# A change to a kernel

A Trainium2 kernel in raw Bass. Each change is traced through the code before it is run; then its result is given, and at the end why.

## The inputs

From the reference program:

~~~python
D_MODEL = 2048
BATCH = 1
SEQ = 512
DEPTH = 1
D_PLE = 256
RMS_EPS = 1e-6
POOL_WINDOWS = (2, 4, 8, 16)
N_POOL_GROUPS = 4
POOL_GROUP_DIM = 128
D_POOL = N_POOL_GROUPS * POOL_GROUP_DIM
N_HEADS = 12
QK_NOPE_DIM = 128
QK_ROPE_DIM = 64
QK_HEAD_DIM = QK_NOPE_DIM + QK_ROPE_DIM
V_HEAD_DIM = 128
Q_LORA_RANK = 512
KV_LORA_RANK = 512
D_ATTN = N_HEADS * V_HEAD_DIM
ROPE_THETA = 10000.0
Q_BLOCK = 128
D_MIX = D_POOL + D_ATTN
D_IN = D_POOL + Q_LORA_RANK + KV_LORA_RANK + QK_ROPE_DIM
PEER_HEADS = 8
PEER_N_KEYS = 128
PEER_N_EXPERTS = PEER_N_KEYS * PEER_N_KEYS
PEER_TOPK = 16
PEER_HALF_DIM = 128
PEER_QUERY_DIM = 2 * PEER_HALF_DIM
PEER_TOKEN_CHUNK = 128
PEER_V_SCALE = 0.5
kernel_name = "hymba_pool_mla_peer_block"
_drawn_inputs = setup_inputs
def setup_inputs(seed: int = 0) -> dict:
    key = jax.random.key(seed)
    ks = jax.random.split(key, 24)
    f32 = jnp.float32
    nrm = lambda k, shape, sc: jax.random.normal(k, shape, f32) * sc
    gain = lambda k, shape: 1.0 + 0.02 * jax.random.normal(k, shape, f32)
    L = DEPTH
    return {
        "x": jax.random.normal(ks[0], (BATCH, SEQ, D_MODEL), f32),
        "p": jax.random.normal(ks[1], (DEPTH, BATCH, SEQ, D_PLE), f32),
        "positions": jnp.broadcast_to(jnp.arange(SEQ, dtype=jnp.int32), (BATCH, SEQ)),
        "mix_norm_g": gain(ks[2], (L, D_MODEL)),
        "w_in": nrm(ks[3], (L, D_MODEL, D_IN), D_MODEL ** -0.5),
        "pool_w": nrm(ks[4], (L, N_POOL_GROUPS, POOL_GROUP_DIM, POOL_GROUP_DIM), POOL_GROUP_DIM ** -0.5),
        "pool_scale": gain(ks[5], (L, D_POOL)),
        "q_norm_g": gain(ks[6], (L, Q_LORA_RANK)),
        "w_uq": nrm(ks[7], (L, Q_LORA_RANK, N_HEADS * QK_HEAD_DIM), Q_LORA_RANK ** -0.5),
        "kv_norm_g": gain(ks[8], (L, KV_LORA_RANK)),
        "w_ukv": nrm(ks[9], (L, KV_LORA_RANK, N_HEADS * (QK_NOPE_DIM + V_HEAD_DIM)), KV_LORA_RANK ** -0.5),
        "w_o": nrm(ks[10], (L, D_MIX, D_MODEL), D_MIX ** -0.5),
        "ffn_norm_g": gain(ks[11], (L, D_MODEL)),
        "peer_wq": nrm(ks[12], (L, D_MODEL, PEER_HEADS * PEER_QUERY_DIM), D_MODEL ** -0.5),
        "peer_sub_keys": nrm(ks[13], (L, PEER_HEADS, 2, PEER_N_KEYS, PEER_HALF_DIM), PEER_HALF_DIM ** -0.5),
        "peer_u": nrm(ks[14], (L, PEER_N_EXPERTS, D_MODEL), D_MODEL ** -0.5),
        "peer_v": nrm(ks[15], (L, PEER_N_EXPERTS, D_MODEL), PEER_V_SCALE),
        "ple_norm_g": gain(ks[16], (L, D_MODEL)),
        "ple_w_gate": nrm(ks[17], (L, D_MODEL, D_MODEL), D_MODEL ** -0.5),
        "ple_w_proj": nrm(ks[18], (L, D_PLE, D_MODEL), D_PLE ** -0.5),
        "final_norm_g": gain(ks[19], (D_MODEL,)),
    }
def setup_inputs(seed=0):
    import zlib
    import numpy as np
    out = dict(_drawn_inputs(seed))
    spreads = {}
    factors = {'pool_scale': 18.488,
     'q_norm_g': 5.738,
     'kv_norm_g': 4.477,
     'ple_norm_g': 64.0,
     'final_norm_g': 8.472,
     'ffn_norm_g': 5.907}
    for name, (base, spread) in spreads.items():
        noise = np.random.default_rng([zlib.crc32(name.encode()), seed]).standard_normal(out[name].shape)
        drawn = base * np.exp(spread * noise) if base else spread * noise
        out[name] = __import__('jax').numpy.asarray(drawn.astype(out[name].dtype))
    for name, factor in factors.items():
        out[name] = (out[name] * factor).astype(out[name].dtype)
    return out
~~~

## The kernel

This version passes the check below. Parts that the changes do not touch are left out, as marked.

~~~python
from contextlib import ExitStack
import concourse.bass as bass
import numpy as np
from concourse import mybir
F32 = mybir.dt.float32
F32R = mybir.dt.float32r
BF16 = mybir.dt.bfloat16
U32 = mybir.dt.uint32
I32 = mybir.dt.int32
ALU = mybir.AluOpType
ACT = mybir.ActivationFunctionType
AX = mybir.AxisListType
P = 128
T = 512
D = 2048
DC = D // P
TC = T // P
EPS = 1e-6
HEADS = 12
LC = 512 // P
QK = 192
SCALE = QK ** -0.5
WINDOWS = (2, 4, 8, 16)
PH = 8
TOPK = 16
NK = 128
HK = PH * TOPK
D_PLE = 256
U_IN = 0
N_IN = 13
U_HEAD = U_IN + N_IN
U_WO = U_HEAD + HEADS
U_WQ = U_WO + DC
U_PEER = U_WQ + 2 * PH
GROUP = 4
N_GROUPS = NK // GROUP
N_PEER = 2 * NK
U_PROJ = U_PEER + N_PEER
U_GATE = U_PROJ + 2
N_UNITS = U_GATE + DC
C_IDENT, C_IOTA, C_MASK, C_DUP = 0, 128, 256, 384
C_GAIN = 512
G_MIX, G_FFN, G_PLE, G_FIN, G_Q, G_KV, G_POOL = (C_GAIN + o for o in (0, 16, 32, 48, 64, 68, 72))
N_GAIN = 76
TB = 32
N_TB = T // TB
OH = 8
def build_block(nc, x_t, p_t, positions, gains, consts, rope_cols, pool_inv, w_in, pool_w, w_head,
                w_o, w_q, keys, u_t, v, w_proj, w_gate, out_t):
    ctx = ExitStack()
    with ctx:
        base = (nc.sbuf_base + 63) // 64 * 64
        g_dram = nc.dram_tensor("gate_matrix", (N_TB, P, NK, TB), F32, kind="Internal").ap()
        def at(name, offset, shape, dtype=F32):
            return nc.alloc_sbuf_tensor_at(name, shape, dtype, offset=base + offset)
        K = 1024
# ... lines 57 to 59 left out
        h_at, one, two, rest = 40 * K, 72 * K, 136 * K, 200 * K
        h = at("h", h_at, [P, DC, T])
        x1_hi = at("x1_hi", one, [P, DC, T], F32R)
        x1_lo = at("x1_lo", one + 32 * K, [P, DC, T], F32R)
        x2_hi = at("x2_hi", two, [P, DC, T], F32R)
        x2_lo = at("x2_lo", two + 32 * K, [P, DC, T], F32R)
# ... lines 66 to 76 left out
        rinv = at("rinv", rest + 3 * K, [P, T])
# ... lines 78 to 120 left out
        hk_t = [at(f"hk_t{i}", one + 2 * K * i, [P, T]) for i in range(3)]
        one_i = [at(f"one_i{i}", one + (6 + 4 * i) * K, [P, OH, NK]) for i in range(2)]
        one_g = [at(f"one_g{i}", one + (14 + 4 * i) * K, [P, OH, NK]) for i in range(2)]
        one_j = [at(f"one_j{i}", one + (22 + 4 * i) * K, [P, OH, NK]) for i in range(2)]
        g_blk = [at(f"g_blk{i}", one + (30 + 16 * i) * K, [P, NK, TB]) for i in range(2)]
        a_hi = [at(f"a_hi{i}", one + 2 * K * i, [P, T], F32R) for i in range(5)]
        a_lo = [at(f"a_lo{i}", one + (10 + 2 * i) * K, [P, T], F32R) for i in range(5)]
        g_tile = [at(f"g_tile{i}", one + (20 + 8 * i) * K, [P, N_TB, GROUP, TB]) for i in range(2)]
        h_s = at("h_s", one + 36 * K, [P, T])
        h_g = at("h_g", one + 38 * K, [P, T])
        h_a = at("h_a", one + 40 * K, [P, T])
        pt = at("pt", one + 44 * K, [P, 2, T])
# ... lines 133 to 138 left out
        bank = [ctx.enter_context(nc.psum_tensor(f"bank{i}", [P, T], F32)) for i in range(8)]
        def sem(name):
            return ctx.enter_context(nc.semaphore(name))
# ... lines 142 to 144 left out
        weights_used = sem("weights_used")
# ... lines 146 to 150 left out
        x1_ready = sem("x1_ready")
# ... lines 152 to 194 left out
        picked_ready = sem("picked_ready")
        gate_in = sem("gate_in")
        gate_exp = sem("gate_exp")
        hk_turned = sem("hk_turned")
        hk_ready = sem("hk_ready")
        oh_i = sem("oh_i")
        oh_g = sem("oh_g")
        oh_j = sem("oh_j")
        g_done = sem("g_done")
        g_out = sem("g_out")
        g_stored = [sem(f"g_stored{i}") for i in range(2)]
        g_in = [sem(f"g_in{i}") for i in range(2)]
        e_scaled, e_gelu, e_gated, e_hi, e_ready = (
            sem(f"e_{n}") for n in ("scaled", "gelu", "gated", "hi", "ready"))
# ... lines 209 to 212 left out
        x3_hi_ready, x3_ready, h3_sq = (sem(f"x3_{n}") for n in ("hi", "ready", "sq"))
# ... lines 214 to 218 left out
        PER_TOPK = 20
        ROPE_STEPS = 11
        ACC = DC + 1
        def a_slot(m, par):
            return m if m or not par else GROUP
        def chunk(tensor, n):
            if isinstance(n, int):
                return tensor[:, n, :]
            return tensor[:, bass.ds(n, 1), :].rearrange("p a t -> p (a t)")
        def peer_unit(g, k):
            return U_PEER + 1 + 8 * g + k
        def peer_slot(k):
            return (U_PEER + 1 + k) % 2
        block = ctx.enter_context(nc.Block())
        @block.sync
        def _(sp):
            def load_unit(u, halves):
                for s in range(2):
                    if not isinstance(u, int) or u > 0:
                        sp.wait_ge(lo_ready, 2 * u - 1 + s)
                    dst, src = halves(s)
                    sp.dma_start(dst, src).then_inc(raw_loaded[s], 16)
            def packed(w, n):
                return lambda s: (raw[s][:, :, :], w[n, :, 8 * s:8 * s + 8, :])
            def v_part(g, quarter):
                vr = v.rearrange("(g m e) (q c) -> g q e m c", g=N_GROUPS, m=GROUP, q=4)
                return lambda s: (raw[s][:, :, :].rearrange("p (m c) e -> p m (c e)", m=2),
                                  vr[g, quarter, :, 2 * s:2 * s + 2, :])
# ... lines 247 to 269 left out
            load_unit(U_WQ, packed(w_q, 0))
            sp.wait_ge(weights_used, U_WQ)
            sp.dma_start(k_all[:, :, :], keys).then_inc(keys_in, 16)
            with sp.Fori(1, 2 * PH) as n:
                load_unit(n + U_WQ, packed(w_q, n))
            load_unit(U_PEER, packed(u_t, 0))
            load_unit(U_PEER + 1, packed(u_t, 1))
            with sp.Fori(0, N_TB // 2) as b2:
                for s in range(2):
                    sp.wait_ge(g_out, (TB // OH) * 2 * (2 * b2 + s + 1))
                    sp.dma_start(g_dram[2 * b2 + s], g_blk[s][:, :, :]).then_inc(g_stored[s], 16)
            for s in range(2):
                sp.wait_ge(g_stored[s], 16 * (N_TB // 2))
            def load_g(g, par):
                sp.dma_start(g_tile[par][:, :, :, :],
                             g_dram[:, :, bass.ds(g * GROUP, GROUP), :].rearrange("b j i t -> j b i t")
                             ).then_inc(g_in[par], 16)
            def peer_group(g, par, first=False, last=False):
                for m in range(1, GROUP):
                    if not (first and m == 1):
                        load_unit(peer_unit(g, m - 1), packed(u_t, g * GROUP + m))
                if not last:
                    if not first:
                        sp.wait_ge(e_gated, GROUP * g)
                    load_g(g + 1, 1 - par)
                    load_unit(peer_unit(g, 3), packed(u_t, (g + 1) * GROUP))
                for q in range(4):
                    load_unit(peer_unit(g, 4 + q - (1 if last else 0)), v_part(g, q))
            load_g(0, 0)
            sp.dma_start(pt[:, :, :], p_t).then_inc(p_in, 16)
            peer_group(0, 0, first=True)
# ... lines 301 to 315 left out
        def _(pe):
# ... lines 317 to 319 left out
                return pe.matmul(out, w_lo[slot][:, blk, :], m_hi, start=False, stop=last)
            def half_in(u, s):
                pe.wait_ge(lo_ready, 2 * u + 1 + s)
            def unit(u, slot, out, x_hi, x_lo):
                for b in range(16):
                    if b % 8 == 0:
                        half_in(u, b // 8)
                    mm = passes(out[:, :], b, slot, x_hi[:, b, :], x_lo[:, b, :], b == 0, b == 15)
                mm.then_inc(weights_used, 1)
            def in_unit(u, slot):
                if not isinstance(u, int) or u >= 2:
                    pe.wait_ge(in_out, u - 1)
                unit(u, slot, bank[slot], x1_hi, x1_lo)
            pe.wait_ge(x1_ready, DC)
            in_unit(0, 0)
            pe.wait_ge(pool_step, DC - 1)
            pe.matmul(bank[7][:, :], ones[:, :], x_acc[:, :], start=True, stop=True).then_inc(stat_sum, 1)
            with pe.Fori(0, 2) as i:
# ... lines 338 to 440 left out
            def key_scores(n, k):
                pe.wait_ge(q_ready, n + 1)
                for t in range(TC):
                    mm = pe.matmul(bank[2 + k][:, t * P:(t + 1) * P], q_f[k][:, t * P:(t + 1) * P],
                                   chunk(k_all, n), start=True, stop=True)
                mm.then_inc(s_done, 1)
# ... lines 447 to 450 left out
            unit(U_WQ + 1, (U_WQ + 1) % 2, bank[1], x2_hi, x2_lo)
            pe.wait_ge(keys_in, 16)
            key_scores(0, 0)
            def query_head(hd):
                for k in range(2):
                    n = 2 * hd + k
                    pe.wait_ge(q_ready, n - 1)
                    unit(n + U_WQ, (U_WQ + k) % 2, bank[k], x2_hi, x2_lo)
                    if not isinstance(n, int) or n > 2:
                        pe.wait_ge(s_ready, n - 2)
                    key_scores(n - 1, (k + 1) % 2)
            query_head(1)
            with pe.Fori(2, PH) as hd:
                query_head(hd)
            pe.wait_ge(s_ready, 2 * PH - 2)
            key_scores(2 * PH - 1, 1)
            pe.wait_ge(topk_step, PER_TOPK * PH)
            pe.wait_ge(s_ready, 2 * PH)
            for i in range(3):
                for t in range(TC):
                    mm = pe.transpose(bank[2 + i][:, t * P:(t + 1) * P],
                                      sel[i][:, t, :, :].rearrange("p h k -> p (h k)"), ident[:, :])
                mm.then_inc(hk_turned, 1)
            def g_group(q, s, first=False):
                pe.wait_ge(oh_g, q + 1)
                pe.wait_ge(oh_j, q + 1)
                for half in range(2):
                    out = bank[6 + half]
                    if not first:
                        pe.wait_ge(g_out, 2 * q - 1 + half)
                    for t in range(4):
                        o = 4 * half + t
                        mm = pe.matmul(out[:, t * P:(t + 1) * P], one_j[s][:, o, :], one_g[s][:, o, :],
                                       start=True, stop=True)
                    mm.then_inc(g_done, 1)
            g_group(0, 0, first=True)
            g_group(1, 1)
            with pe.Fori(1, T // OH // 2) as q2:
                for s in range(2):
                    g_group(2 * q2 + s, s)
            def first_product(j, u, slot, b, first=False):
                if not first:
                    pe.wait_ge(e_scaled, j - 1)
                unit(u, slot, bank[b], x2_hi, x2_lo)
            def second_product(g, par, q, u, slot, first=False):
                if q == 0:
                    pe.wait_ge(e_ready, GROUP * g + GROUP)
                half_in(u, 0)
                half_in(u, 1)
                for c in range(4):
                    if not (first and q == 0):
                        pe.wait_ge(v_added, 16 * g + 4 * q - 3 + c)
                    for m in range(GROUP):
                        a = a_slot(m, par)
                        mm = passes(bank[2 + c][:, :], 4 * m + c, slot, a_hi[a][:, :], a_lo[a][:, :],
                                    m == 0, m == GROUP - 1)
                    mm.then_inc(v_done if c < 3 else weights_used, 1)
            def peer_group(g, par, first=False, last=False):
                for m in range(1, GROUP):
                    first_product(g * GROUP + m, peer_unit(g, m - 1), peer_slot(m - 1), m % 2, first and m == 1)
                if not last:
                    first_product((g + 1) * GROUP, peer_unit(g, 3), peer_slot(3), 0)
                for q in range(4):
                    k = 4 + q - (1 if last else 0)
                    second_product(g, par, q, peer_unit(g, k), peer_slot(k), first)
            first_product(0, U_PEER, U_PEER % 2, 0, first=True)
            peer_group(0, 0, first=True)
            peer_group(1, 1)
            with pe.Fori(1, N_GROUPS // 2 - 1) as g2:
# ... lines 520 to 547 left out
        def _(act):
            def hi(u, slot, halves=(0, 1)):
                for s in halves:
                    act.wait_ge(raw_loaded[s], 16 * u + 16)
                    if s == 0 and not (isinstance(u, int) and u < 2):
                        act.wait_ge(weights_used, u - 1)
                    act.activation(w_hi[slot][:, 8 * s:8 * s + 8, :], raw[s][:, :, :], ACT.Copy)\
                       .then_inc(hi_ready, 1)
            def alone():
                act.wait_ge(small_in, 16)
# ... lines 558 to 651 left out
            def score_out(n, k):
                act.wait_ge(s_done, n + 1)
                act.activation(s_f[k][:, :, :].rearrange("p t n -> p (t n)"), bank[2 + k][:, :], ACT.Copy)\
                   .then_inc(s_ready, 1)
            def gates(hd):
                act.wait_ge(gate_in, hd + 1)
                act.activation(b_exp[:, :, :], b_exp[:, :, :], ACT.Exp).then_inc(gate_exp, 1)
            hi(U_WQ + 1, (U_WQ + 1) % 2)
            std(3, rinv)
            hi(U_WQ + 2, (U_WQ + 2) % 2)
            score_out(0, 0)
            with act.Fori(1, PH) as i:
                hi(2 * i + U_WQ + 1, (U_WQ + 1) % 2)
                score_out(2 * i - 1, 1)
                hi(2 * i + U_WQ + 2, (U_WQ + 2) % 2)
                gates(i - 1)
                score_out(2 * i, 0)
            score_out(2 * PH - 1, 1)
            gates(PH - 1)
            for i in range(3):
                act.wait_ge(hk_turned, i + 1)
                act.activation(hk_t[i][:, :], bank[2 + i][:, :], ACT.Copy).then_inc(hk_ready, 1)
            def g_evict(blk2, s, q):
                for half in range(2):
                    act.wait_ge(g_done, 2 * ((TB // OH) * (2 * blk2 + s) + q) + half + 1)
                    t0 = OH * q + 4 * half
                    act.activation(g_blk[s][:, :, t0:t0 + 4].rearrange("p i t -> p t i"),
                                   bank[6 + half][:, :].rearrange("p (t i) -> p t i", i=NK), ACT.Copy)\
                       .then_inc(g_out, 1)
            for s in range(2):
                for q in range(TB // OH):
                    g_evict(0, s, q)
            with act.Fori(1, N_TB // 2) as b2:
                for s in range(2):
                    act.wait_ge(g_stored[s], 16 * b2)
                    for q in range(TB // OH):
                        g_evict(b2, s, q)
            def activate(j, a):
                act.wait_ge(e_scaled, j + 1)
                act.activation(h_g[:, :], h_s[:, :], ACT.Gelu_apprx_tanh).then_inc(e_gelu, 1)
                act.wait_ge(e_gated, j + 1)
                act.activation(a_hi[a][:, :], h_a[:, :], ACT.Copy).then_inc(e_hi, 1)
# ... lines 694 to 698 left out
                    act.wait_ge(acc_step, ACC + c)
                act.activation(bank[6 + c % 2][:, :], h[:, c, :], ACT.Square).then_inc(h3_sq, 1)
            def peer_group(g, par, last=False):
                for m in range(1, GROUP):
                    hi(peer_unit(g, m), peer_slot(m))
                    activate(g * GROUP + m, a_slot(m, par))
                if not last:
                    hi(peer_unit(g, 4), peer_slot(4))
                    activate((g + 1) * GROUP, a_slot(0, 1 - par))
                for q in range(4):
                    k = 5 + q - (1 if last else 0)
                    hi(peer_unit(g, k), peer_slot(k))
                    if last:
                        for c in range(4 * q, 4 * q + 4):
                            third_hi(c)
            for s in range(2):
                act.wait_ge(g_stored[s], 16 * (N_TB // 2))
            act.wait_ge(p_in, 16)
            for c in range(2):
                act.activation(pt_hi[:, c, :], pt[:, c, :], ACT.Copy).then_inc(p_hi, 1)
            hi(U_PEER + 1, peer_slot(0))
            activate(0, a_slot(0, 0))
            with act.Fori(0, N_GROUPS // 2 - 1) as g2:
                peer_group(2 * g2, 0)
# ... lines 723 to 751 left out
        def _(dve):
            def lo(u, slot, halves=(0, 1)):
                for s in halves:
                    dve.wait_ge(hi_ready, 2 * u + s + 1)
                    dve.tensor_tensor(w_lo[slot][:, 8 * s:8 * s + 8, :], raw[s][:, :, :],
                                      w_hi[slot][:, 8 * s:8 * s + 8, :].bitcast(F32), ALU.subtract)\
                       .then_inc(lo_ready, 1)
# ... lines 759 to 902 left out
            def step_by_step(done):
                k = [0]
                def step(ins, max_next=False):
                    k[0] += 1
                    ins.then_inc(topk_step, 1)
                    if max_next:
                        before_max(topk_step, done + k[0])
                    else:
                        dve.wait_ge(topk_step, done + k[0])
                return step, k
            def query_out(n, k):
                dve.wait_ge(weights_used, n + U_WQ + 1)
                dve.tensor_tensor(q_f[k][:, :], bank[k][:, :], rinv[:, :], ALU.mult).then_inc(q_ready, 1)
            LOWEST = -3.0e38
            def top16(step, values, index, src, cut, n):
# ... lines 918 to 930 left out
            def half_topk(step, n, p):
                before_max(s_ready, n + 1)
                top16(step, t_v[p], t_i[p], s_f[p], s_cut, NK)
                step(dve.tensor_copy(t_if[p][:, :, :], t_i[p][:, :, :]))
            def pair_topk(step, hd):
                step(dve.tensor_tensor(cand[:, :, :, :],
                                       t_v[0][:, :, :].unsqueeze(3).to_broadcast([P, TC, TOPK, TOPK]),
                                       t_v[1][:, :, :].unsqueeze(2).to_broadcast([P, TC, TOPK, TOPK]), ALU.add),
                     max_next=True)
                top16(step, b_v, b_pos, cand[:, :, :, :].rearrange("p t a b -> p t (a b)"), cand_cut, TOPK * TOPK)
                dve.tensor_tensor(b_exp[:, :, :], b_v[:, :, :], b_v[:, :, 0:1].to_broadcast([P, TC, TOPK]),
                                  ALU.subtract).then_inc(gate_in, 1)
                flat = b_pos[:, :, :].rearrange("p t k -> p (t k)")
                dve.tensor_scalar(pos_hl[0][:, :], flat, 4, None, ALU.logical_shift_right)
# ... lines 945 to 960 left out
                    ins = dve.tensor_reduce(chosen(p), picked[p][:, :, :].rearrange("p (t k) m -> p t k m", t=TC),
                                            AX.X, ALU.add)
                step(ins)
            def topk_head(hd, between=None):
                step, k = step_by_step(PER_TOPK * hd)
                half_topk(step, 2 * hd, 0)
                if between:
                    between()
                half_topk(step, 2 * hd + 1, 1)
                pair_topk(step, hd)
                assert k[0] == PER_TOPK
            lo(U_WQ + 1, (U_WQ + 1) % 2)
            inverse(3, rinv, D)
            query_out(0, 0)
            lo(U_WQ + 2, (U_WQ + 2) % 2)
            query_out(1, 1)
            with dve.Fori(1, PH) as i:
                lo(2 * i + U_WQ + 1, (U_WQ + 1) % 2)
                def next_query():
                    query_out(2 * i, 0)
                    lo(2 * i + U_WQ + 2, (U_WQ + 2) % 2)
                topk_head(i - 1, next_query)
                query_out(2 * i + 1, 1)
            topk_head(PH - 1)
            def one_hots(q, s, first=False):
                o = [P, OH, NK]
                if not first:
                    dve.wait_ge(oh_g, q - 1)
                dve.tensor_tensor(one_i[s][:, :, :], iota[:, None, :].to_broadcast(o),
                                  hk_t[0][:, bass.ds(OH * q, OH)].unsqueeze(2).to_broadcast(o), ALU.is_equal)\
                   .then_inc(oh_i, 1)
                if not first:
                    dve.wait_ge(g_done, 2 * q - 2)
                dve.tensor_tensor(one_j[s][:, :, :], iota[:, None, :].to_broadcast(o),
                                  hk_t[1][:, bass.ds(OH * q, OH)].unsqueeze(2).to_broadcast(o), ALU.is_equal)\
                   .then_inc(oh_j, 1)
            dve.wait_ge(hk_ready, 3)
            one_hots(0, 0, first=True)
            one_hots(1, 1, first=True)
            with dve.Fori(1, T // OH // 2) as q2:
                for s in range(2):
                    one_hots(2 * q2 + s, s)
            def activated(j, m, n_tile, b, a):
                par, n = n_tile
                dve.wait_ge(weights_used, n_unit[0] + 1)
                dve.tensor_tensor(h_s[:, :], bank[b][:, :], rinv[:, :], ALU.mult).then_inc(e_scaled, 1)
                dve.wait_ge(e_gelu, j + 1)
                dve.wait_ge(g_in[par], 16 * n + 16)
                dve.tensor_tensor(h_a[:, :].rearrange("p (b t) -> p b t", t=TB),
                                  h_g[:, :].rearrange("p (b t) -> p b t", t=TB), g_tile[par][:, :, m, :], ALU.mult)\
                   .then_inc(e_gated, 1)
                dve.wait_ge(e_hi, j + 1)
                dve.tensor_tensor(a_lo[a][:, :], h_a[:, :], a_hi[a][:, :].bitcast(F32), ALU.subtract)\
                   .then_inc(e_ready, 1)
            n_unit = [0]
            def peer_group(g, g2, par, last=False):
                for m in range(1, GROUP):
                    lo(peer_unit(g, m), peer_slot(m))
                    n_unit[0] = peer_unit(g, m - 1)
                    activated(g * GROUP + m, m, (par, g2), m % 2, a_slot(m, par))
                if not last:
                    lo(peer_unit(g, 4), peer_slot(4))
                    n_unit[0] = peer_unit(g, 3)
                    activated((g + 1) * GROUP, 0, (1 - par, g2 + par), 0, a_slot(0, 1 - par))
                for q in range(4):
                    k = 4 + q - (1 if last else 0)
                    lo(peer_unit(g, k + 1), peer_slot(k + 1), halves=(0,))
                    for c in range(4):
                        if c < 3:
                            dve.wait_ge(v_done, 12 * g + 3 * q + c + 1)
                        else:
                            dve.wait_ge(weights_used, peer_unit(g, k) + 1)
                        hc = h[:, 4 * q + c, :]
                        dve.tensor_tensor(hc, bank[2 + c][:, :], hc, ALU.add).then_inc(v_added, 1)
                        if c == 0:
                            lo(peer_unit(g, k + 1), peer_slot(k + 1), halves=(1,))
                    if last:
                        for c in range(4 * q, 4 * q + 4):
                            third_lo(c)
# ... lines 1040 to 1049 left out
                dve.tensor_tensor(pt_lo[:, c, :], pt[:, c, :], pt_hi[:, c, :].bitcast(F32), ALU.subtract)\
                   .then_inc(p_ready, 1)
            acc_clear(1)
            lo(U_PEER + 1, peer_slot(0))
            n_unit[0] = U_PEER
            activated(0, 0, (0, 0), 0, a_slot(0, 0))
            with dve.Fori(0, N_GROUPS // 2 - 1) as g2:
                peer_group(2 * g2, g2, 0)
                peer_group(2 * g2 + 1, g2, 1)
# ... lines 1059 to 1150 left out
def _rope_columns():
    freq = np.float32(10000.0) ** (-np.arange(0, 64, 2, dtype=np.float32) / np.float32(64))
    phase = np.repeat(np.array([np.pi / 2, np.pi / 2, np.pi, 0.0]), 32)
    return np.stack([np.tile(freq, 4), phase], 1).astype(np.float32)
# ... lines 1155 to 1157 left out
def kernel(x, p, positions, mix_norm_g, w_in, pool_w, pool_scale, q_norm_g, w_uq, kv_norm_g, w_ukv, w_o,
# ... lines 1159 to 1190 left out
    aps = {n: nc.dram_tensor(f"in_{n}", v.shape, mybir.dt.from_np(v.dtype), kind="ExternalInput").ap()
           for n, v in arrays.items()}
    out = nc.dram_tensor("out_t", (P, DC, T), F32, kind="ExternalOutput").ap()
# ... lines 1194 to 1197 left out
~~~

## The check

Each version is built for the chip and then run in the instruction-level simulator with its race detector on. The run must end, and the outputs must be finite and agree with the reference within bounds. A version can fail by a data race, a semaphore race, a deadlock, NaN or inf, wrong values, a read of memory that it has not written, or a refusal by the build. The simulator fills memory that was never written with NaN and refuses most reads of bytes that still belong to an earlier tile. The race detector takes semaphore waits and drains, with what follows from them, as order. Queue order serves between TensorE's matmuls and transposes, except in the row-tile case below; on another engine it does not order a compute instruction's write after an earlier compute instruction's read, whatever the distance. It also counts as data races, when nothing orders them, two engines on one PSUM bank and 32-partition quadrant, reads included; two matmuls from different row tiles of one tiling mode into one bank and quadrant; and two Pool instructions in which different Q7 cores both read or both write the same 16 partitions, the cores being counted from each operand's start partition. A wait on an engine's compute instruction covers its earlier compute instructions. Most reads of SBUF or PSUM bytes last written under another tensor's name are refused, padding included.

## Change 1, to the kernel above

~~~diff
--- before.py
+++ after.py
@@ -31,10 +31,14 @@
 U_HEAD = U_IN + N_IN
 U_WO = U_HEAD + HEADS
 U_WQ = U_WO + DC
-U_PEER = U_WQ + 2 * PH
 GROUP = 4
 N_GROUPS = NK // GROUP
-N_PEER = 2 * NK
+U_ALONE = U_WQ + 2 * PH + 2 * (PH - 1)
+ALONE = 3
+U_BLOCK = U_ALONE + ALONE
+U_PEER = U_WQ + 2 * PH + N_GROUPS
+PER_GROUP = 7
+N_PEER = PER_GROUP * N_GROUPS
 U_PROJ = U_PEER + N_PEER
 U_GATE = U_PROJ + 2
 N_UNITS = U_GATE + DC
@@ -50,6 +54,7 @@
     ctx = ExitStack()
     with ctx:
         base = (nc.sbuf_base + 63) // 64 * 64
+        h_dram = nc.dram_tensor("spilled_scores", (N_GROUPS, P, T), F32, kind="Internal").ap()
         g_dram = nc.dram_tensor("gate_matrix", (N_TB, P, NK, TB), F32, kind="Internal").ap()
         def at(name, offset, shape, dtype=F32):
             return nc.alloc_sbuf_tensor_at(name, shape, dtype, offset=base + offset)
@@ -123,9 +128,11 @@
         one_g = [at(f"one_g{i}", one + (14 + 4 * i) * K, [P, OH, NK]) for i in range(2)]
         one_j = [at(f"one_j{i}", one + (22 + 4 * i) * K, [P, OH, NK]) for i in range(2)]
         g_blk = [at(f"g_blk{i}", one + (30 + 16 * i) * K, [P, NK, TB]) for i in range(2)]
+        h_out = at("h_out", one + 62 * K, [P, T])
         a_hi = [at(f"a_hi{i}", one + 2 * K * i, [P, T], F32R) for i in range(5)]
         a_lo = [at(f"a_lo{i}", one + (10 + 2 * i) * K, [P, T], F32R) for i in range(5)]
         g_tile = [at(f"g_tile{i}", one + (20 + 8 * i) * K, [P, N_TB, GROUP, TB]) for i in range(2)]
+        h_pre = [at(f"h_pre{i}", one + (56 + 2 * i) * K, [P, T]) for i in range(2)]
         h_s = at("h_s", one + 36 * K, [P, T])
         h_g = at("h_g", one + 38 * K, [P, T])
         h_a = at("h_a", one + 40 * K, [P, T])
@@ -195,6 +202,9 @@
         picked_ready = sem("picked_ready")
         gate_in = sem("gate_in")
         gate_exp = sem("gate_exp")
+        spill_out = sem("spill_out")
+        spill_stored = sem("spill_stored")
+        h_in = [sem(f"h_in{i}") for i in range(2)]
         hk_turned = sem("hk_turned")
         hk_ready = sem("hk_ready")
         oh_i = sem("oh_i")
@@ -226,9 +236,11 @@
                 return tensor[:, n, :]
             return tensor[:, bass.ds(n, 1), :].rearrange("p a t -> p (a t)")
         def peer_unit(g, k):
-            return U_PEER + 1 + 8 * g + k
-        def peer_slot(k):
-            return (U_PEER + 1 + k) % 2
+            return g * PER_GROUP + U_PEER + 1 + k
+        def peer_slot(k, par):
+            return (U_PEER + 1 + k + par) % 2
+        def spilled(n):
+            return n * GROUP + GROUP - 1
         block = ctx.enter_context(nc.Block())
         @block.sync
         def _(sp):
@@ -270,31 +282,44 @@
             load_unit(U_WQ, packed(w_q, 0))
             sp.wait_ge(weights_used, U_WQ)
             sp.dma_start(k_all[:, :, :], keys).then_inc(keys_in, 16)
-            with sp.Fori(1, 2 * PH) as n:
-                load_unit(n + U_WQ, packed(w_q, n))
-            load_unit(U_PEER, packed(u_t, 0))
-            load_unit(U_PEER + 1, packed(u_t, 1))
-            with sp.Fori(0, N_TB // 2) as b2:
+            load_unit(U_WQ + 1, packed(w_q, 1))
+            with sp.Fori(1, PH) as i:
+                for k in range(2):
+                    load_unit(4 * i + U_WQ - 2 + 2 * k, packed(w_q, 2 * i + k))
+                    load_unit(4 * i + U_WQ - 1 + 2 * k, packed(u_t, spilled(2 * i - 2 + k)))
+            for n in range(ALONE + 2):
+                load_unit(U_ALONE + n, packed(u_t, spilled(2 * (PH - 1) + n)))
+            def store_block(b, s):
+                sp.wait_ge(g_out, (TB // OH) * 2 * (b + 1))
+                sp.dma_start(g_dram[b], g_blk[s][:, :, :]).then_inc(g_stored[s], 16)
+            with sp.Fori(0, N_TB // 2 - 2) as b2:
                 for s in range(2):
-                    sp.wait_ge(g_out, (TB // OH) * 2 * (2 * b2 + s + 1))
-                    sp.dma_start(g_dram[2 * b2 + s], g_blk[s][:, :, :]).then_inc(g_stored[s], 16)
+                    load_unit(2 * b2 + s + U_BLOCK + 2, packed(u_t, spilled(2 * b2 + s + 2 * PH + 3)))
+                    store_block(2 * b2 + s, s)
+            load_unit(U_PEER - 1, packed(u_t, spilled(N_GROUPS - 1)))
+            store_block(N_TB - 4, 0)
+            for n in range(3):
+                load_unit(U_PEER + n, packed(u_t, n))
+                store_block(N_TB - 3 + n, (n + 1) % 2)
             for s in range(2):
                 sp.wait_ge(g_stored[s], 16 * (N_TB // 2))
+            sp.wait_ge(spill_stored, 16 * N_GROUPS)
             def load_g(g, par):
                 sp.dma_start(g_tile[par][:, :, :, :],
                              g_dram[:, :, bass.ds(g * GROUP, GROUP), :].rearrange("b j i t -> j b i t")
                              ).then_inc(g_in[par], 16)
+                sp.dma_start(h_pre[par][:, :], h_dram[g]).then_inc(h_in[par], 16)
             def peer_group(g, par, first=False, last=False):
-                for m in range(1, GROUP):
-                    if not (first and m == 1):
+                if not first:
+                    for m in range(1, GROUP - 1):
                         load_unit(peer_unit(g, m - 1), packed(u_t, g * GROUP + m))
                 if not last:
                     if not first:
                         sp.wait_ge(e_gated, GROUP * g)
                     load_g(g + 1, 1 - par)
-                    load_unit(peer_unit(g, 3), packed(u_t, (g + 1) * GROUP))
+                    load_unit(peer_unit(g, 2), packed(u_t, (g + 1) * GROUP))
                 for q in range(4):
-                    load_unit(peer_unit(g, 4 + q - (1 if last else 0)), v_part(g, q))
+                    load_unit(peer_unit(g, 3 + q - (1 if last else 0)), v_part(g, q))
             load_g(0, 0)
             sp.dma_start(pt[:, :, :], p_t).then_inc(p_in, 16)
             peer_group(0, 0, first=True)
@@ -320,18 +345,22 @@
                 return pe.matmul(out, w_lo[slot][:, blk, :], m_hi, start=False, stop=last)
             def half_in(u, s):
                 pe.wait_ge(lo_ready, 2 * u + 1 + s)
-            def unit(u, slot, out, x_hi, x_lo):
+            def unit(u, slot, out, x_hi, x_lo, before=None, quarter_done=None):
                 for b in range(16):
                     if b % 8 == 0:
                         half_in(u, b // 8)
+                    if before:
+                        before(b)
                     mm = passes(out[:, :], b, slot, x_hi[:, b, :], x_lo[:, b, :], b == 0, b == 15)
-                mm.then_inc(weights_used, 1)
+                    if b == 15:
+                        mm.then_inc(weights_used, 1)
+                    if quarter_done and b % 4 == 3:
+                        quarter_done(b // 4)
             def in_unit(u, slot):
                 if not isinstance(u, int) or u >= 2:
                     pe.wait_ge(in_out, u - 1)
                 unit(u, slot, bank[slot], x1_hi, x1_lo)
-            pe.wait_ge(x1_ready, DC)
-            in_unit(0, 0)
+            unit(0, 0, bank[0], x1_hi, x1_lo, before=lambda b: pe.wait_ge(x1_ready, b + 1))
             pe.wait_ge(pool_step, DC - 1)
             pe.matmul(bank[7][:, :], ones[:, :], x_acc[:, :], start=True, stop=True).then_inc(stat_sum, 1)
             with pe.Fori(0, 2) as i:
@@ -451,24 +480,31 @@
             unit(U_WQ + 1, (U_WQ + 1) % 2, bank[1], x2_hi, x2_lo)
             pe.wait_ge(keys_in, 16)
             key_scores(0, 0)
+            def spill(n, k, u, slot, quarter_done=None):
+                if not isinstance(n, int) or n >= 2:
+                    pe.wait_ge(spill_out, n - 1)
+                unit(u, slot, bank[4 + k], x2_hi, x2_lo, quarter_done=quarter_done)
             def query_head(hd):
                 for k in range(2):
                     n = 2 * hd + k
                     pe.wait_ge(q_ready, n - 1)
-                    unit(n + U_WQ, (U_WQ + k) % 2, bank[k], x2_hi, x2_lo)
+                    unit(4 * hd + U_WQ - 2 + 2 * k, U_WQ % 2, bank[k], x2_hi, x2_lo)
                     if not isinstance(n, int) or n > 2:
                         pe.wait_ge(s_ready, n - 2)
                     key_scores(n - 1, (k + 1) % 2)
+                    spill(n - 2, k, 4 * hd + U_WQ - 1 + 2 * k, (U_WQ + 1) % 2)
             query_head(1)
             with pe.Fori(2, PH) as hd:
                 query_head(hd)
             pe.wait_ge(s_ready, 2 * PH - 2)
             key_scores(2 * PH - 1, 1)
+            for e in range(ALONE):
+                spill(2 * (PH - 1) + e, e % 2, U_ALONE + e, (U_ALONE + e) % 2)
             pe.wait_ge(topk_step, PER_TOPK * PH)
             pe.wait_ge(s_ready, 2 * PH)
             for i in range(3):
                 for t in range(TC):
-                    mm = pe.transpose(bank[2 + i][:, t * P:(t + 1) * P],
+                    mm = pe.transpose(bank[i][:, t * P:(t + 1) * P],
                                       sel[i][:, t, :, :].rearrange("p h k -> p (h k)"), ident[:, :])
                 mm.then_inc(hk_turned, 1)
             def g_group(q, s, first=False):
@@ -483,14 +519,21 @@
                         mm = pe.matmul(out[:, t * P:(t + 1) * P], one_j[s][:, o, :], one_g[s][:, o, :],
                                        start=True, stop=True)
                     mm.then_inc(g_done, 1)
-            g_group(0, 0, first=True)
-            g_group(1, 1)
-            with pe.Fori(1, T // OH // 2) as q2:
-                for s in range(2):
-                    g_group(2 * q2 + s, s)
-            def first_product(j, u, slot, b, first=False):
-                if not first:
-                    pe.wait_ge(e_scaled, j - 1)
+            def g_block(b, k):
+                n = b + 2 * (PH - 1) + ALONE
+                spill(n, (ALONE + k) % 2, b + U_BLOCK, (U_BLOCK + k) % 2, quarter_done=groups(b))
+            def groups(b):
+                return lambda e: g_group(b * (TB // OH) + e, e % 2, first=isinstance(b, int) and b == 0 and e == 0)
+            g_block(0, 0)
+            g_block(1, 1)
+            with pe.Fori(1, N_TB // 2 - 1) as b2:
+                for k in range(2):
+                    g_block(2 * b2 + k, k)
+            g_block(N_TB - 2, 0)
+            unit(U_PEER, U_PEER % 2, bank[0], x2_hi, x2_lo, quarter_done=groups(N_TB - 1))
+            def first_product(u, slot, b, scaled):
+                if scaled is not None:
+                    pe.wait_ge(e_scaled, scaled)
                 unit(u, slot, bank[b], x2_hi, x2_lo)
             def second_product(g, par, q, u, slot, first=False):
                 if q == 0:
@@ -506,14 +549,12 @@
                                     m == 0, m == GROUP - 1)
                     mm.then_inc(v_done if c < 3 else weights_used, 1)
             def peer_group(g, par, first=False, last=False):
-                for m in range(1, GROUP):
-                    first_product(g * GROUP + m, peer_unit(g, m - 1), peer_slot(m - 1), m % 2, first and m == 1)
-                if not last:
-                    first_product((g + 1) * GROUP, peer_unit(g, 3), peer_slot(3), 0)
+                for k, scaled in enumerate((g * GROUP - 1, g * GROUP + 1, g * GROUP + 2)[:2 if last else 3]):
+                    first_product(peer_unit(g, k), peer_slot(k, par), (1 + k + par) % 2,
+                                  None if first and k == 0 else scaled)
                 for q in range(4):
-                    k = 4 + q - (1 if last else 0)
-                    second_product(g, par, q, peer_unit(g, k), peer_slot(k), first)
-            first_product(0, U_PEER, U_PEER % 2, 0, first=True)
+                    k = 3 + q - (1 if last else 0)
+                    second_product(g, par, q, peer_unit(g, k), peer_slot(k, par), first)
             peer_group(0, 0, first=True)
             peer_group(1, 1)
             with pe.Fori(1, N_GROUPS // 2 - 1) as g2:
@@ -656,36 +697,66 @@
             def gates(hd):
                 act.wait_ge(gate_in, hd + 1)
                 act.activation(b_exp[:, :, :], b_exp[:, :, :], ACT.Exp).then_inc(gate_exp, 1)
+            def spill(n, k, u):
+                if not isinstance(n, int) or n >= 1:
+                    alone()
+                    act.wait_ge(spill_stored, 16 * n)
+                act.wait_ge(weights_used, u + 1)
+                act.activation(h_out[:, :], bank[4 + k][:, :], ACT.Copy).then_inc(spill_out, 1)
+                act.wait_ge(spill_out, n + 1)
+                act.dma_start(h_dram[n], h_out[:, :]).then_inc(spill_stored, 16)
             hi(U_WQ + 1, (U_WQ + 1) % 2)
             std(3, rinv)
-            hi(U_WQ + 2, (U_WQ + 2) % 2)
+            hi(U_WQ + 2, U_WQ % 2)
             score_out(0, 0)
-            with act.Fori(1, PH) as i:
-                hi(2 * i + U_WQ + 1, (U_WQ + 1) % 2)
+            def choice(i):
+                u = 4 * i + U_WQ - 2
+                hi(u + 1, (U_WQ + 1) % 2)
                 score_out(2 * i - 1, 1)
-                hi(2 * i + U_WQ + 2, (U_WQ + 2) % 2)
+                hi(u + 2, U_WQ % 2)
+                spill(2 * i - 2, 0, u + 1)
+                hi(u + 3, (U_WQ + 1) % 2)
+                score_out(2 * i, 0)
+                hi(u + 4, U_WQ % 2)
                 gates(i - 1)
-                score_out(2 * i, 0)
+                spill(2 * i - 1, 1, u + 3)
+            choice(1)
+            with act.Fori(2, PH) as i:
+                choice(i)
             score_out(2 * PH - 1, 1)
-            gates(PH - 1)
+            for e in range(ALONE):
+                if e == ALONE - 1:
+                    gates(PH - 1)
+                hi(U_ALONE + e + 1, (U_ALONE + e + 1) % 2)
+                spill(2 * (PH - 1) + e, e % 2, U_ALONE + e)
             for i in range(3):
                 act.wait_ge(hk_turned, i + 1)
-                act.activation(hk_t[i][:, :], bank[2 + i][:, :], ACT.Copy).then_inc(hk_ready, 1)
-            def g_evict(blk2, s, q):
+                act.activation(hk_t[i][:, :], bank[i][:, :], ACT.Copy).then_inc(hk_ready, 1)
+            def g_evict(b, s, q):
                 for half in range(2):
-                    act.wait_ge(g_done, 2 * ((TB // OH) * (2 * blk2 + s) + q) + half + 1)
+                    act.wait_ge(g_done, 2 * ((TB // OH) * b + q) + half + 1)
                     t0 = OH * q + 4 * half
                     act.activation(g_blk[s][:, :, t0:t0 + 4].rearrange("p i t -> p t i"),
                                    bank[6 + half][:, :].rearrange("p (t i) -> p t i", i=NK), ACT.Copy)\
                        .then_inc(g_out, 1)
+            def g_block(b, s, last=False):
+                g_evict(b, s, 0)
+                hi(b + U_BLOCK + 1, (U_BLOCK + 1 + s) % 2, halves=(0,))
+                g_evict(b, s, 1)
+                hi(b + U_BLOCK + 1, (U_BLOCK + 1 + s) % 2, halves=(1,))
+                g_evict(b, s, 2)
+                if not last:
+                    spill(b + 2 * (PH - 1) + ALONE, (ALONE + s) % 2, b + U_BLOCK)
+                g_evict(b, s, 3)
             for s in range(2):
-                for q in range(TB // OH):
-                    g_evict(0, s, q)
-            with act.Fori(1, N_TB // 2) as b2:
+                g_block(s, s)
+            with act.Fori(1, N_TB // 2 - 1) as b2:
                 for s in range(2):
                     act.wait_ge(g_stored[s], 16 * b2)
-                    for q in range(TB // OH):
-                        g_evict(b2, s, q)
+                    g_block(2 * b2 + s, s)
+            for s in range(2):
+                act.wait_ge(g_stored[s], 16 * (N_TB // 2 - 1))
+                g_block(N_TB - 2 + s, s, last=s == 1)
             def activate(j, a):
                 act.wait_ge(e_scaled, j + 1)
                 act.activation(h_g[:, :], h_s[:, :], ACT.Gelu_apprx_tanh).then_inc(e_gelu, 1)
@@ -699,15 +770,17 @@
                     act.wait_ge(acc_step, ACC + c)
                 act.activation(bank[6 + c % 2][:, :], h[:, c, :], ACT.Square).then_inc(h3_sq, 1)
             def peer_group(g, par, last=False):
-                for m in range(1, GROUP):
-                    hi(peer_unit(g, m), peer_slot(m))
-                    activate(g * GROUP + m, a_slot(m, par))
+                for k in range(2):
+                    hi(peer_unit(g, k + 1), peer_slot(k + 1, par))
+                    activate(g * GROUP + k + 1, a_slot(k + 1, par))
                 if not last:
-                    hi(peer_unit(g, 4), peer_slot(4))
+                    hi(peer_unit(g, 3), peer_slot(3, par))
+                activate(g * GROUP + 3, a_slot(3, par))
+                if not last:
                     activate((g + 1) * GROUP, a_slot(0, 1 - par))
                 for q in range(4):
-                    k = 5 + q - (1 if last else 0)
-                    hi(peer_unit(g, k), peer_slot(k))
+                    k = 4 + q - (1 if last else 0)
+                    hi(peer_unit(g, k), peer_slot(k, par))
                     if last:
                         for c in range(4 * q, 4 * q + 4):
                             third_hi(c)
@@ -716,7 +789,6 @@
             act.wait_ge(p_in, 16)
             for c in range(2):
                 act.activation(pt_hi[:, c, :], pt[:, c, :], ACT.Copy).then_inc(p_hi, 1)
-            hi(U_PEER + 1, peer_slot(0))
             activate(0, a_slot(0, 0))
             with act.Fori(0, N_GROUPS // 2 - 1) as g2:
                 peer_group(2 * g2, 0)
@@ -910,8 +982,8 @@
                     else:
                         dve.wait_ge(topk_step, done + k[0])
                 return step, k
-            def query_out(n, k):
-                dve.wait_ge(weights_used, n + U_WQ + 1)
+            def query_out(n, k, u):
+                dve.wait_ge(weights_used, u + 1)
                 dve.tensor_tensor(q_f[k][:, :], bank[k][:, :], rinv[:, :], ALU.mult).then_inc(q_ready, 1)
             LOWEST = -3.0e38
             def top16(step, values, index, src, cut, n):
@@ -932,12 +1004,13 @@
                 before_max(s_ready, n + 1)
                 top16(step, t_v[p], t_i[p], s_f[p], s_cut, NK)
                 step(dve.tensor_copy(t_if[p][:, :, :], t_i[p][:, :, :]))
-            def pair_topk(step, hd):
+            def best_pairs(step):
                 step(dve.tensor_tensor(cand[:, :, :, :],
                                        t_v[0][:, :, :].unsqueeze(3).to_broadcast([P, TC, TOPK, TOPK]),
                                        t_v[1][:, :, :].unsqueeze(2).to_broadcast([P, TC, TOPK, TOPK]), ALU.add),
                      max_next=True)
                 top16(step, b_v, b_pos, cand[:, :, :, :].rearrange("p t a b -> p t (a b)"), cand_cut, TOPK * TOPK)
+            def keys_and_gates(step, hd):
                 dve.tensor_tensor(b_exp[:, :, :], b_v[:, :, :], b_v[:, :, 0:1].to_broadcast([P, TC, TOPK]),
                                   ALU.subtract).then_inc(gate_in, 1)
                 flat = b_pos[:, :, :].rearrange("p t k -> p (t k)")
@@ -961,27 +1034,33 @@
                     ins = dve.tensor_reduce(chosen(p), picked[p][:, :, :].rearrange("p (t k) m -> p t k m", t=TC),
                                             AX.X, ALU.add)
                 step(ins)
-            def topk_head(hd, between=None):
-                step, k = step_by_step(PER_TOPK * hd)
-                half_topk(step, 2 * hd, 0)
-                if between:
-                    between()
-                half_topk(step, 2 * hd + 1, 1)
-                pair_topk(step, hd)
-                assert k[0] == PER_TOPK
             lo(U_WQ + 1, (U_WQ + 1) % 2)
             inverse(3, rinv, D)
-            query_out(0, 0)
-            lo(U_WQ + 2, (U_WQ + 2) % 2)
-            query_out(1, 1)
+            query_out(0, 0, U_WQ)
+            lo(U_WQ + 2, U_WQ % 2)
+            query_out(1, 1, U_WQ + 1)
             with dve.Fori(1, PH) as i:
-                lo(2 * i + U_WQ + 1, (U_WQ + 1) % 2)
-                def next_query():
-                    query_out(2 * i, 0)
-                    lo(2 * i + U_WQ + 2, (U_WQ + 2) % 2)
-                topk_head(i - 1, next_query)
-                query_out(2 * i + 1, 1)
-            topk_head(PH - 1)
+                u = 4 * i + U_WQ - 2
+                step, k = step_by_step(PER_TOPK * (i - 1))
+                lo(u + 1, (U_WQ + 1) % 2)
+                half_topk(step, 2 * i - 2, 0)
+                query_out(2 * i, 0, u)
+                lo(u + 2, U_WQ % 2)
+                half_topk(step, 2 * i - 1, 1)
+                lo(u + 3, (U_WQ + 1) % 2)
+                best_pairs(step)
+                query_out(2 * i + 1, 1, u + 2)
+                lo(u + 4, U_WQ % 2)
+                keys_and_gates(step, i - 1)
+                assert k[0] == PER_TOPK
+            step, k = step_by_step(PER_TOPK * (PH - 1))
+            lo(U_ALONE + 1, (U_ALONE + 1) % 2)
+            half_topk(step, 2 * PH - 2, 0)
+            half_topk(step, 2 * PH - 1, 1)
+            lo(U_ALONE + 2, U_ALONE % 2)
+            best_pairs(step)
+            lo(U_ALONE + 3, (U_ALONE + 1) % 2)
+            keys_and_gates(step, PH - 1)
             def one_hots(q, s, first=False):
                 o = [P, OH, NK]
                 if not first:
@@ -995,15 +1074,25 @@
                                   hk_t[1][:, bass.ds(OH * q, OH)].unsqueeze(2).to_broadcast(o), ALU.is_equal)\
                    .then_inc(oh_j, 1)
             dve.wait_ge(hk_ready, 3)
-            one_hots(0, 0, first=True)
-            one_hots(1, 1, first=True)
-            with dve.Fori(1, T // OH // 2) as q2:
+            def g_block(b, s, first=False):
+                for e in range(TB // OH):
+                    one_hots((TB // OH) * b + e, e % 2, first=first and e < 2)
+                    if e in (1, 2):
+                        lo(b + U_BLOCK + 1, (U_BLOCK + 1 + s) % 2, halves=(e - 1,))
+            g_block(0, 0, first=True)
+            g_block(1, 1)
+            with dve.Fori(1, N_TB // 2) as b2:
                 for s in range(2):
-                    one_hots(2 * q2 + s, s)
-            def activated(j, m, n_tile, b, a):
-                par, n = n_tile
-                dve.wait_ge(weights_used, n_unit[0] + 1)
-                dve.tensor_tensor(h_s[:, :], bank[b][:, :], rinv[:, :], ALU.mult).then_inc(e_scaled, 1)
+                    g_block(2 * b2 + s, s)
+            def activated(j, m, par, n, u, b):
+                a = a_slot(m, par)
+                if m == GROUP - 1:
+                    dve.wait_ge(h_in[par], 16 * n + 16)
+                    scores = h_pre[par]
+                else:
+                    dve.wait_ge(weights_used, u + 1)
+                    scores = bank[b]
+                dve.tensor_tensor(h_s[:, :], scores[:, :], rinv[:, :], ALU.mult).then_inc(e_scaled, 1)
                 dve.wait_ge(e_gelu, j + 1)
                 dve.wait_ge(g_in[par], 16 * n + 16)
                 dve.tensor_tensor(h_a[:, :].rearrange("p (b t) -> p b t", t=TB),
@@ -1012,19 +1101,18 @@
                 dve.wait_ge(e_hi, j + 1)
                 dve.tensor_tensor(a_lo[a][:, :], h_a[:, :], a_hi[a][:, :].bitcast(F32), ALU.subtract)\
                    .then_inc(e_ready, 1)
-            n_unit = [0]
             def peer_group(g, g2, par, last=False):
-                for m in range(1, GROUP):
-                    lo(peer_unit(g, m), peer_slot(m))
-                    n_unit[0] = peer_unit(g, m - 1)
-                    activated(g * GROUP + m, m, (par, g2), m % 2, a_slot(m, par))
+                for k in range(2):
+                    lo(peer_unit(g, k + 1), peer_slot(k + 1, par))
+                    activated(g * GROUP + k + 1, k + 1, par, g2, peer_unit(g, k), (1 + k + par) % 2)
                 if not last:
-                    lo(peer_unit(g, 4), peer_slot(4))
-                    n_unit[0] = peer_unit(g, 3)
-                    activated((g + 1) * GROUP, 0, (1 - par, g2 + par), 0, a_slot(0, 1 - par))
+                    lo(peer_unit(g, 3), peer_slot(3, par))
+                activated(g * GROUP + 3, 3, par, g2, None, None)
+                if not last:
+                    activated((g + 1) * GROUP, 0, 1 - par, g2 + par, peer_unit(g, 2), (3 + par) % 2)
                 for q in range(4):
-                    k = 4 + q - (1 if last else 0)
-                    lo(peer_unit(g, k + 1), peer_slot(k + 1), halves=(0,))
+                    k = 3 + q - (1 if last else 0)
+                    lo(peer_unit(g, k + 1), peer_slot(k + 1, par), halves=(0,))
                     for c in range(4):
                         if c < 3:
                             dve.wait_ge(v_done, 12 * g + 3 * q + c + 1)
@@ -1033,7 +1121,7 @@
                         hc = h[:, 4 * q + c, :]
                         dve.tensor_tensor(hc, bank[2 + c][:, :], hc, ALU.add).then_inc(v_added, 1)
                         if c == 0:
-                            lo(peer_unit(g, k + 1), peer_slot(k + 1), halves=(1,))
+                            lo(peer_unit(g, k + 1), peer_slot(k + 1, par), halves=(1,))
                     if last:
                         for c in range(4 * q, 4 * q + 4):
                             third_lo(c)
@@ -1050,9 +1138,7 @@
                 dve.tensor_tensor(pt_lo[:, c, :], pt[:, c, :], pt_hi[:, c, :].bitcast(F32), ALU.subtract)\
                    .then_inc(p_ready, 1)
             acc_clear(1)
-            lo(U_PEER + 1, peer_slot(0))
-            n_unit[0] = U_PEER
-            activated(0, 0, (0, 0), 0, a_slot(0, 0))
+            activated(0, 0, 0, 0, U_PEER, 0)
             with dve.Fori(0, N_GROUPS // 2 - 1) as g2:
                 peer_group(2 * g2, g2, 0)
                 peer_group(2 * g2 + 1, g2, 1)
~~~

### Trace

**Step 1. Hunks in order.**
- Constants: `U_ALONE`, `U_BLOCK`, `PER_GROUP = 7`. `U_PEER` moves.
- Memory: `h_dram`; `h_out` at one+62K; `h_pre` at one+56K and one+58K.
- Semaphores: `spill_out`, `spill_stored`, `h_in[2]`.
- `peer_unit` and `peer_slot(k, par)` are redefined, and `spilled` is added.
- SP: load order changes, `store_block` is added, and `load_g` gains a second DMA.
- PE: `unit` gains `before` and `quarter_done`. Unit 0 waits on `x1_ready` per chunk. `spill` uses banks 4/5, transposes go to banks 0..2, `g_block` interleaves groups, and the peer order changes.
- ACT: `spill`, `choice`, a tail over `ALONE`, `g_block`, peer order.
- DVE: `query_out` takes a unit. `pair_topk` splits into `best_pairs` and `keys_and_gates`. Also changed: the tail, `g_block`, `activated`.

**Step 2. Unit numbering.** With PH=8, `U_ALONE` = U_WQ+16+14 = U_WQ+30, `U_BLOCK` = U_WQ+33 and `U_PEER` = U_WQ+48 = U_BLOCK+15. Spilled scores: 14 in the head loop, 3 alone, 15 in blocks 0..14, which is 32 = `N_GROUPS`. Peer: the last group's final unit is `peer_unit(31,5)` = U_PEER+1+217+5 = U_PEER+223, and `U_PROJ` = U_PEER+224. Counts agree.

**Step 3. New SBUF.** `h_out` occupies 62K..64K and `g_blk[1]` occupies 46K..62K, so they touch without overlap. `h_pre` overlaps `g_blk[1]`, but SP waits both `g_stored` at 128 before `load_g(0, 0)`. It also waits `spill_stored` at 512, so `h_dram` is complete. The users of one+62K in the head phase, and the place of `pt_hi`, are in omitted lines. Nothing is concluded there.

**Step 4. Unit 0.** `before=lambda b: pe.wait_ge(x1_ready, b + 1)` precedes the reads of chunk b. The producers of `x1_ready` are left out. The old wait used DC, which fits one increment per chunk.

**Step 5. Head loop, i=1, u=U_WQ+2.** ACT: hi(+3), score 1, hi(+4), spill 0, hi(+5), score 2, hi(+6), gates(0), spill 1. DVE: lo(+3), half 0, query 2, lo(+4), half 1, lo(+5), best_pairs, query 3, lo(+6), keys_and_gates. Is any hi behind something that DVE supplies later? hi(+4) needs raw, reloaded after lo(+3), and unit +2 done, which PE runs early. hi(+6) stands before gates(0) on ACT, while lo(+6) stands before keys_and_gates on DVE. Thus lo(+6) gets its `hi_ready`, then `gate_in` rises to 1 and gates(0) proceeds. The trip completes.

Could `score_out(2, 0)` overwrite `s_f[0]` while half 0 still reads it? `s_done` 3 needs `key_scores(2)`, which needs `q_ready` 3, and `query_out(2)` follows half 0 and its step waits. Closed.

Middle and last trips have the same form. At i=7, u=U_WQ+26: hi(u+4) is hi(U_ALONE) and gates(6) follows it.

**Step 6. Spill banks.** PE waits `spill_out` ≥ n-1 before writing bank 4+n%2, so score n-2 has been read. In ACT, `act.wait_ge(spill_stored, 16 * n)` protects `h_out`, and the wait on `spill_out` n+1 precedes the store. Only one store is in flight, so the count is unambiguous. Closed.

**Step 7. The tail after the loop.** The loop has hi before gates. Does the tail keep that order?

ACT executes:
- `score_out(15, 1)`
- e=0: hi(U_ALONE+1), spill(14)
- e=1: hi(U_ALONE+2), spill(15)
- e=2: `if e == ALONE - 1: gates(PH - 1)`, then hi(U_ALONE+3), spill(16)

DVE executes:
- lo(U_ALONE+1)
- half_topk 14, half_topk 15
- lo(U_ALONE+2)
- best_pairs
- `lo(U_ALONE + 3, (U_ALONE + 1) % 2)`
- `keys_and_gates(step, PH - 1)`

`gates(7)` begins with `act.wait_ge(gate_in, hd + 1)`, value 8. The loop gives seven increments, i=1..7. The eighth is `.then_inc(gate_in, 1)` at the head of the final `keys_and_gates`.

DVE reaches that only past lo(U_ALONE+3), whose first half does `dve.wait_ge(hi_ready, 2 * u + s + 1)`, value 2·U_ALONE+7. Each unit adds two, so after hi(U_ALONE+2) the count is 2(U_ALONE+3) = 2·U_ALONE+6. The missing increment is the first activation of hi(U_ALONE+3), which ACT issues after gates(7).

**Step 8. Could another path release either wait?** Is `gate_in` raised in `best_pairs`? Its printed body has one add and `top16`; the gate subtraction moved to `keys_and_gates`. Could ACT pass a blocked wait? The Trainium skill's PSUM page states that ScalarE and VectorE queues are strict FIFO, and the wait stands in ACT's own stream ahead of hi. Another increment of `hi_ready` would have to come from hi of that unit, which ACT alone performs. `ALONE` is 3, so the branch falls exactly at e=2. The cycle is: ACT waits for `gate_in` 8, DVE waits for `hi_ready` 2·U_ALONE+7. No schedule avoids it.

PE meanwhile can finish unit U_ALONE+2, then stops at `topk_step` 160. SP stops at loading U_ALONE+4, since lo(U_ALONE+3) never happens. All engines stall.

**Step 9. Is the stall reached?** Earlier tail waits: spill(14) needs unit U_ALONE, whose lo came in trip 7. Spill(15) needs lo(U_ALONE+1), the first DVE tail line. Halves 14 and 15 need `s_ready` 16, given by `score_out(15, 1)`. All are met, so both engines arrive at the cycle.

**Step 10. Remaining places.** Block phase: at b=14, ACT waits `g_stored[0]` ≥ 112, which is stores 0,2..12, seven of them. At b=15 it waits `g_stored[1]` ≥ 112 through store 13. hi(b+U_BLOCK+1) needs unit b-1 finished, true once group 0 of b is evicted. DVE places lo after one_hots 1 and 2, which ACT can feed. Spill precedes evict 3 and needs from PE only the unit, which PE finishes before group 3. No cycle.

Transposes into banks 0..2 follow `topk_step` 160 and `s_ready` 16, so old readers are done. Peer banks alternate 0|1,0,1|0,1,0, and the `e_scaled` waits 4g-1, 4g+1, 4g+2 match the score two uses back. `h_pre[1-par]` is reloaded after `e_gated` 4g, past its read for score 4g-1. No fault found.

**Step 11. Weighing.** The certain fault is the tail cycle between gates(7) and lo(U_ALONE+3). Printed `x1_lo` covers the bytes of `h_out` earlier, and omitted lines could hide a use of them that nothing orders, but no printed line shows one. The forecast is that the run stops there, with ACT and DVE waiting on each other.

Verdict before the run: it deadlocks (chance of passing: 2 in 100).

### Result

The version deadlocked.

~~~text
DeadlockException: Deadlock detected!
simulate(): machine quiescent with 17 timeline(s) still parked — deadlock:
  core 0 I-3108: parked on SemWait { wait: SyncWait { sync_type: semaphore, id: 161, ant_name: Some("topk_step"), wait_mode: sem_ge_imm, wait_value: Some(160), wait_reg: None }, receive_overhead_ns: 12 }
  core 0 I-392: parked on SemWait { wait: SyncWait { sync_type: semaphore, id: 103, ant_name: Some("lo_ready"), wait_mode: sem_ge_imm, wait_value: Some(149), wait_reg: None }, receive_overhead_ns: 0 }
  core 0 I-7122: parked on SemWait { wait: SyncWait { sync_type: semaphore, id: 164, ant_name: Some("gate_in"), wait_mode: sem_ge_imm, wait_value: Some(8), wait_reg: None }, receive_overhead_ns: 8 }
  core 0 I-8781: parked on SemWait { wait: SyncWait { sync_type: semaphore, id: 102, ant_name: Some("hi_ready"), wait_mode: sem_ge_imm, wait_value: Some(149), wait_reg: None }, receive_overhead_ns: 7 }
[cut]
~~~

## Trying a fix

Step 7 found this fault. U_ALONE is 71, so hi_ready 149 is the first half of lo(U_ALONE+3), which precedes the increment that gate_in 8 needs. lo_ready 149 and topk_step 160 follow from it. The printed list is cut. hi must precede gates.

~~~diff
--- before.py
+++ after.py
@@ -726,7 +726,7 @@
             score_out(2 * PH - 1, 1)
             for e in range(ALONE):
+                hi(U_ALONE + e + 1, (U_ALONE + e + 1) % 2)
                 if e == ALONE - 1:
                     gates(PH - 1)
-                hi(U_ALONE + e + 1, (U_ALONE + e + 1) % 2)
                 spill(2 * (PH - 1) + e, e % 2, U_ALONE + e)
             for i in range(3):
~~~

hi(U_ALONE+3) needs only its raw halves and unit U_ALONE+1 finished, neither of which depends on gates(7). It then feeds lo(U_ALONE+3), so keys_and_gates raises gate_in to 8 before gates(7) has to pass. No count or address changes. The remaining risk is a fault that the stall hid, in the block phase, the peer phase or the left-out layout around h_out; the printed waits show none. Chance of passing: 88 in 100.

The patched version passed the check.

The run confirms that the moved `hi` breaks the cycle and that no fault hidden by the stall shows in this check; it does not bear on a chip, where the patched version was not run. The patch cures the fault: it adds no wait, gives up no part of the change and leaves every spill in place. The printed loop body `choice` already had this order, so no other place needs mending.

## Why change 1 failed

The deciding rule comes from the code: each engine's stream meets its waits in order, so an increment that stands behind a blocked wait cannot release it. Before the change the last `topk_head(PH - 1)` held no `lo`, so nothing that raised `gate_in` depended on a later `hi`.

A chip would hang too (not run): independent engines synchronise only through semaphores, and no other instruction gives either of the two missing increments.

The trace in hindsight. The forecast before the first run was right. Steps 7 and 8 decided it, and step 8's stalls of PE and SP also match the message. The result shows that both engines get as far as the cycle, as step 9 held. The patched version's pass settles the doubts about layout in step 3 and the `x1_ready` increments in step 4, both of which rested on left-out lines, as far as this check goes; it also supports step 10's reading of the block and peer phases.

To carry over. When two engines' tails after a software-pipelined loop are rewritten by hand, write both instruction orders side by side for the tail as well as for the loop, and check that no engine waits for a result that another produces only after work the first has yet to issue.
